# A change to a kernel

A Trainium2 kernel in Tile. Each change is traced through the code before it is run; then its result is given, and at the end why.

## The inputs

From the reference program:

~~~python
D_MODEL = 1024
BATCH = 1
SEQ = 512
DEPTH = 2
N_META = 16
CHUNK = 64
N_PAD = CHUNK - N_META
GDN_HEADS = D_MODEL // 128
GDN_DK = 128
GDN_DV = 128
GDN_QK = GDN_HEADS * GDN_DK
GDN_V = GDN_HEADS * GDN_DV
CONV_K = 5
CONV_DIM = 2 * GDN_QK + GDN_V
RET_HEADS = D_MODEL // 256
RET_DK = 256
RET_DV = 512
RET_QK = RET_HEADS * RET_DK
RET_V = RET_HEADS * RET_DV
ROPE_BASE = 10000.0
FFN_HIDDEN = -(-8 * D_MODEL // (3 * 256)) * 256
SPLIT_SIZES = (CONV_DIM, GDN_V, 2 * GDN_HEADS, 2 * GDN_HEADS, RET_QK, RET_QK, RET_V, RET_V, D_MODEL, D_MODEL)
N_IN = CONV_DIM + GDN_V + 4 * GDN_HEADS + 2 * RET_QK + 2 * RET_V + 2 * D_MODEL
EPS = 1e-6
kernel_name = "hybrid_gdn_retention_encoder"
_drawn_inputs = setup_inputs
def setup_inputs(seed: int = 0) -> dict:
    key = jax.random.key(seed)
    ks = jax.random.split(key, 20)
    f32 = jnp.float32
    def dense(k, shape, fan_in):
        return jax.random.normal(k, shape, f32) * (fan_in ** -0.5)
    def gain(k, shape):
        return 1.0 + 0.02 * jax.random.normal(k, shape, f32)
    x = jax.random.normal(ks[0], (BATCH, SEQ, D_MODEL), f32)
    meta_tokens = jax.random.normal(ks[1], (N_META, D_MODEL), f32)
    norm_mix = gain(ks[2], (DEPTH, D_MODEL))
    w_in = dense(ks[3], (DEPTH, D_MODEL, N_IN), D_MODEL)
    conv_w = dense(ks[4], (DEPTH, CONV_K, CONV_DIM), CONV_K)
    gdn_a_log = jnp.log(jax.random.uniform(ks[5], (DEPTH, 2, GDN_HEADS), f32, 1.0, 16.0))
    dt = jnp.exp(jax.random.uniform(ks[6], (DEPTH, 2, GDN_HEADS), f32, math.log(1e-3), math.log(1e-1)))
    gdn_dt_bias = dt + jnp.log(-jnp.expm1(-dt))
    gdn_norm = gain(ks[7], (DEPTH, GDN_DV))
    base_logit = jnp.log(2.0 ** (5.0 + jnp.arange(RET_HEADS, dtype=f32)) - 1.0)
    ret_decay_logit = base_logit + 0.1 * jax.random.normal(ks[8], (DEPTH, 2, RET_HEADS), f32)
    w_up_a = dense(ks[9], (DEPTH, GDN_V, D_MODEL), GDN_V)
    w_up_b = dense(ks[10], (DEPTH, RET_V, D_MODEL), RET_V)
    w_out = dense(ks[11], (DEPTH, D_MODEL, D_MODEL), D_MODEL)
    norm_ffn = gain(ks[12], (DEPTH, D_MODEL))
    w_ffn_in = dense(ks[13], (DEPTH, D_MODEL, 2 * FFN_HIDDEN), D_MODEL)
    w_ffn_out = dense(ks[14], (DEPTH, FFN_HIDDEN, D_MODEL), FFN_HIDDEN)
    norm_final = gain(ks[15], (D_MODEL,))
    return {"x": x, "meta_tokens": meta_tokens, "norm_mix": norm_mix, "w_in": w_in, "conv_w": conv_w,
            "gdn_a_log": gdn_a_log, "gdn_dt_bias": gdn_dt_bias, "gdn_norm": gdn_norm,
            "ret_decay_logit": ret_decay_logit, "w_up_a": w_up_a, "w_up_b": w_up_b, "w_out": w_out,
            "norm_ffn": norm_ffn, "w_ffn_in": w_ffn_in, "w_ffn_out": w_ffn_out, "norm_final": norm_final}
def setup_inputs(seed=0):
    import zlib
    import numpy as np
    out = dict(_drawn_inputs(seed))
    spreads = {}
    factors = {'gdn_norm': 5.774, 'norm_ffn': 2.815, 'norm_final': 2.862}
    for name, (base, spread) in spreads.items():
        noise = np.random.default_rng([zlib.crc32(name.encode()), seed]).standard_normal(out[name].shape)
        drawn = base * np.exp(spread * noise) if base else spread * noise
        out[name] = __import__('jax').numpy.asarray(drawn.astype(out[name].dtype))
    for name, factor in factors.items():
        out[name] = (out[name] * factor).astype(out[name].dtype)
    return out
~~~

## The kernel

This version passes the check below.

~~~python
from contextlib import ExitStack
import numpy as np
import concourse.bass as bass
import concourse.tile as tile
from concourse import mybir
from concourse._compat import with_exitstack
F32 = mybir.dt.float32
F32R = mybir.dt.float32r
AF = mybir.ActivationFunctionType
ALU = mybir.AluOpType
AX = mybir.AxisListType
PSUM = bass.MemoryType.PSUM
DRAM = bass.MemoryType.DRAM
P = 128
D = 1024
KT = D // P
NM = 16
SEQ = 512
L = NM + SEQ
NC = 4
NCH = NC + 1
DEPTH = 2
H = 8
RH = 4
DV = 512
FFN = 2816
FT = FFN // P
EPS = 1e-6
SW = L + 400
NA = 80.0
NB = 100.0
NL = 75.0
GF = 2
VERB = False
DC = 'sync'
DS = 'sync'
DL = 'gpsimd'
UB = 5
TB = 4
TCKW = dict(schedule_with_timeline_sim=True)
PRI = 300
WB = (2, 3)
C_Z, C_AB, C_QB, C_KB, C_VB, C_GB, C_GA, C_GT = 3072, 4096, 4128, 5152, 6176, 8224, 10272, 11296
def host_constants():
    j = np.arange(P)[:, None]
    i = np.arange(P)[None, :]
    f = np.float32
    big = f(-30000.0)
    blk = j // 32
    half = 64
    inv = 10000.0 ** (-np.arange(P, dtype=np.float64) / P)
    ang = inv[:, None] * np.arange(L, dtype=np.float64)[None, :]
    rel = (np.arange(SW)[None, :] - 400) - j
    cols = {
        "ident": np.eye(P),
        "ones": np.ones((P, P)),
        "triF": (j <= i) * 1.0,
        "triB": (j >= i) * 1.0,
        "maskF": np.where(i >= j, 0.0, big),
        "maskB": np.where(i <= j, 0.0, big),
        "lvF": ((j // half == i // half) & (blk % 2 == 1) & ((i // 32) % 2 == 0)) * 1.0,
        "lvB": ((j // half == i // half) & (blk % 2 == 0) & ((i // 32) % 2 == 1)) * 1.0,
        "bm": (blk == np.arange(4)[None, :]) * 1.0,
        "cos": np.cos(ang),
        "sin": np.sin(ang),
        "rel": rel,
    }
    off, n = {}, 0
    for k, v in cols.items():
        off[k] = (n, v.shape[1])
        n += v.shape[1]
    a = np.concatenate([np.asarray(v, f) for v in cols.values()], axis=1)
    return np.ascontiguousarray(a), off
CONST, COFF = host_constants()
def bc(ap, shape):
    return ap.to_broadcast(shape)
@with_exitstack
def trunk(ctx: ExitStack, tc: tile.TileContext, x, meta, norm_mix, w_in, conv_w, a_log, dt_bias, gdn_norm,
          ret_logit, w_up_a, w_up_b, w_out, norm_ffn, w_ffn_in, w_ffn_out, norm_final, constd, out):
    nc = tc.nc
    cp = ctx.enter_context(tc.tile_pool(name="cp", bufs=1))
    dp = ctx.enter_context(tc.tile_pool(name="dp", bufs=1, space=DRAM))
    wp = ctx.enter_context(tc.tile_pool(name="wp", bufs=2))
    xp = ctx.enter_context(tc.tile_pool(name="xp", bufs=1))
    tp = ctx.enter_context(tc.tile_pool(name="tp", bufs=TB))
    pmm = ctx.enter_context(tc.tile_pool(name="pmm", bufs=2, space=PSUM))
    pmx = ctx.enter_context(tc.tile_pool(name="pmx", bufs=2, space=PSUM))
    pmc = ctx.enter_context(tc.tile_pool(name="pmc", bufs=4, space=PSUM))
    def mm(o, l, r, start=True, stop=True):
        nc.tensor.matmul(o, lhsT=l, rhs=r, start=start, stop=stop)
    def stt(o, a, s, b, op0, op1, eng=None):
        (eng or nc.vector).scalar_tensor_tensor(out=o, in0=a, scalar=s, in1=b, op0=op0, op1=op1)
    def tt(o, a, b, op, eng=None):
        (eng or nc.vector).tensor_tensor(out=o, in0=a, in1=b, op=op)
    def ts(o, a, s, op, eng=None, s2=None, op2=None):
        kw = {} if op2 is None else {"op1": op2}
        (eng or nc.vector).tensor_scalar(out=o, in0=a, scalar1=s, scalar2=s2, op0=op, **kw)
    def act(o, a, f, **kw):
        nc.scalar.activation(o, a, f, **kw)
    def tmp(name="t"):
        return tp.tile([P, L + 4], F32, name=name, tag="t")
    def ctmp(name="u"):
        return tp.tile([P, L + 4], F32, name=name, tag="u", bufs=UB)
    def pt(name="px"):
        return pmx.tile([P, 512], F32, name=name, tag="mx")
    def ct(name="pc"):
        return pmc.tile([P, 512], F32, name=name, tag="mc")
    MUL, ADD, SUB, MIN = ALU.mult, ALU.add, ALU.subtract, ALU.min
    cst = {}
    for k in ("ident", "ones", "triF", "triB", "maskF", "maskB", "lvF", "lvB", "bm", "cos", "sin"):
        o, n = COFF[k]
        cst[k] = cp.tile([P, n], F32, name="c_" + k)
        nc.sync.dma_start(cst[k], constd[:, o:o + n])
    ident, ones = cst["ident"], cst["ones"]
    biasc = cp.tile([P, 4], F32, name="biasc")
    nc.vector.memset(biasc[:, 0:1], EPS)
    nc.vector.memset(biasc[:, 1:2], 4 * 256 * EPS)
    nc.vector.memset(biasc[:, 2:3], 4 * 128 * EPS * 4 * EPS)
    cw = cp.tile([P, DEPTH, 120], F32, name="cw")
    for l in range(DEPTH):
        raw = tp.tile([120, P], F32, name="cwr", tag="t")
        nc.sync.dma_start(raw, conv_w[l].rearrange("t (i p) -> (t i) p", p=P))
        ps = pt()
        nc.tensor.transpose(ps[:, :120], raw, ident[:120, :120])
        nc.vector.tensor_copy(cw[:, l, :], ps[:, :120])
    gain = cp.tile([P, 42], F32, name="gain")
    raw = tp.tile([42, P], F32, name="gr", tag="t")
    nc.sync.dma_start(raw[0:16, :], norm_mix.rearrange("l (i p) -> (l i) p", p=P))
    nc.sync.dma_start(raw[16:32, :], norm_ffn.rearrange("l (i p) -> (l i) p", p=P))
    nc.sync.dma_start(raw[32:40, :], norm_final.rearrange("(i p) -> i p", p=P))
    nc.sync.dma_start(raw[40:42, :], gdn_norm)
    ps = pt()
    nc.tensor.transpose(ps[:, :42], raw, ident[:42, :42])
    nc.vector.tensor_copy(gain, ps[:, :42])
    prm = cp.tile([P, 80], F32, name="prm")
    nc.sync.dma_start(prm[:, 0:32], a_log.rearrange("l d h -> (l d h)").partition_broadcast(P))
    nc.sync.dma_start(prm[:, 32:64], dt_bias.rearrange("l d h -> (l d h)").partition_broadcast(P))
    nc.sync.dma_start(prm[:, 64:80], ret_logit.rearrange("l d h -> (l d h)").partition_broadcast(P))
    def softplus(o, z, n):
        t = [tp.tile([P, 80], F32, name=f"sp{q}", tag="u", bufs=UB)[:, :n] for q in range(4)]
        y, s, s2, q = t
        act(y, z, AF.Abs)
        act(y, y, AF.Exp, scale=-1.0)
        ts(s, y, 2.0, ADD)
        nc.vector.reciprocal(s, s)
        tt(s, s, y, MUL)
        tt(s2, s, s, MUL)
        ts(q, s2, 1.0 / 15.0, MUL)
        for k in (13, 11, 9, 7, 5, 3):
            stt(q, q, 1.0 / k, s2, ADD, MUL)
        stt(q, q, 1.0, s, ADD, MUL)
        ts(s, z, 0.0, ALU.max)
        stt(o, q, 2.0, s, MUL, ADD)
    nea = cp.tile([P, 32], F32, name="nea")
    act(nea, prm[:, 0:32], AF.Exp)
    ts(nea, nea, -1.0, MUL)
    lg = cp.tile([P, 16], F32, name="lg")
    ts(lg, prm[:, 64:80], -1.0, MUL)
    softplus(lg, lg, 16)
    lgn = cp.tile([P, 16], F32, name="lgn")
    nc.vector.tensor_copy(lgn, lg)
    ts(lg, lg, -1.0, MUL)
    hd = dp.tile([KT, P, L], F32, name="hd")
    def split(hi, lo, src):
        nc.scalar.copy(hi, src)
        tt(lo, src, hi.bitcast(F32), SUB)
    def weights(src, c0, kt=8):
        with tc.high_priority(offset=PRI):
            raw = wp.tile([P, 8, P], F32, name="wraw", tag="wraw", bufs=WB[0])
            nc.sync.dma_start(raw[:, :kt], src[:, c0:c0 + P].rearrange("(k p) c -> p k c", p=P))
            hi = wp.tile([P, 8, P], F32R, name="whi", tag="whi", bufs=WB[1])
            lo = wp.tile([P, 8, P], F32R, name="wlo", tag="wlo", bufs=WB[1])
            split(hi[:, :kt], lo[:, :kt], raw[:, :kt])
        return hi, lo
    def mm3(ps, w, xh, xl, kt, n0, n, first=True, last=True, k0=0):
        hi, lo = w
        for k in range(kt):
            a, b = xh(k0 + k)[:, n0:n0 + n], xl(k0 + k)[:, n0:n0 + n]
            mm(ps[:, :n], hi[:, k, :], a, start=first and k == 0, stop=False)
            mm(ps[:, :n], hi[:, k, :], b, start=False, stop=False)
            mm(ps[:, :n], lo[:, k, :], a, start=False, stop=last and k == kt - 1)
    FULL = [(0, 264), (264, 264)]
    TAIL = [(NM, 512)]
    def rsqrt(dst, src, scale, bias):
        act(dst, src, AF.Ln, scale=scale, bias=bias)
        act(dst, dst, AF.Exp, scale=-0.5)
    def norm(hs, g0, halves):
        t0 = halves[0][0]
        accs = tmp("nacc")
        for i in range(KT):
            sq = accs if i == 0 else tmp("nsq")
            act(sq[:, t0:L], hs[i][:, t0:L], AF.Square)
            if i:
                tt(accs[:, t0:L], accs[:, t0:L], sq[:, t0:L], ADD)
        rs = tmp("nrs")
        for n0, n in halves:
            ps = pt("nps")
            mm(ps[:, :n], ones, accs[:, n0:n0 + n])
            rsqrt(rs[:, n0:n0 + n], ps[:, :n], 1.0 / D, biasc[:, 0:1])
        xh, xl = [], []
        for i in range(KT):
            xn = tmp("nxn")
            stt(xn[:, t0:L], hs[i][:, t0:L], gain[:, g0 + i:g0 + i + 1], rs[:, t0:L], MUL, MUL)
            a = xp.tile([P, L], F32R, name="xh", tag="xh", bufs=8)
            b = xp.tile([P, L], F32R, name="xl", tag="xl", bufs=8)
            split(a[:, t0:L], b[:, t0:L], xn[:, t0:L])
            xh.append(a)
            xl.append(b)
        return xh, xl
    with tc.tile_pool(name="ip", bufs=1) as ip:
        xt = ip.tile([P, NC, D], F32, name="xt")
        nc.sync.dma_start(xt, x[0].rearrange("(c p) d -> p c d", p=P))
        mt = ip.tile([NM, D], F32, name="mt")
        nc.sync.dma_start(mt, meta)
        hs = []
        for i in range(KT):
            h = ip.tile([P, L], F32, name="h0", tag="h0", bufs=8)
            ps = pt()
            for c in range(NC):
                nc.tensor.transpose(ps[:, c * P:(c + 1) * P], xt[:, c, i * P:(i + 1) * P], ident)
            nc.vector.tensor_copy(h[:, NM:L], ps)
            ps = pt()
            nc.tensor.transpose(ps[:, 0:NM], mt[:, i * P:(i + 1) * P], ident[:NM, :NM])
            nc.scalar.copy(h[:, 0:NM], ps[:, 0:NM])
            nc.sync.dma_start(hd[i], h)
            hs.append(h)
        xn = norm(hs, 0, FULL)
    for l in range(DEPTH):
        xn = layer(tc, nc, locals(), l, xn)
def layer(tc, nc, env, l, xn):
    (x, cp, dp, wp, xp, tp, mm, stt, tt, ts, act, tmp, ctmp, pt, ct, pmm, cst, ident, ones, biasc, cw, gain, prm, softplus,
     nea, lg, lgn, hd, split, weights, mm3, FULL, TAIL, rsqrt, norm, constd, out, w_in, w_up_a, w_up_b, w_out,
     w_ffn_in, w_ffn_out, MUL, ADD, SUB, MIN) = (env[k] for k in (
        "x", "cp", "dp", "wp", "xp", "tp", "mm", "stt", "tt", "ts", "act", "tmp", "ctmp", "pt", "ct", "pmm", "cst", "ident", "ones",
        "biasc", "cw", "gain", "prm", "softplus", "nea", "lg", "lgn", "hd", "split", "weights", "mm3", "FULL", "TAIL",
        "rsqrt", "norm", "constd", "out", "w_in", "w_up_a", "w_up_b", "w_out", "w_ffn_in", "w_ffn_out",
        "MUL", "ADD", "SUB", "MIN"))
    last = l == DEPTH - 1
    tail = TAIL if last else FULL
    t0 = NM if last else 0
    W = w_in[l]
    def acc(tiles):
        return lambda k: tiles[k]
    def project(src, c0, nt, xs, halves, consume, kts=(8,)):
        xh, xl = xs
        for t in range(nt):
            pss = [pmm.tile([P, 512], F32, name="mmps", tag="mm") for _ in halves]
            k0 = 0
            for j, kt in enumerate(kts):
                w = weights(src[k0 * P:(k0 + kt) * P], c0 + t * P, kt)
                for (n0, n), ps in zip(halves, pss):
                    mm3(ps, w, acc(xh), acc(xl), kt, n0, n, first=j == 0, last=j == len(kts) - 1, k0=k0)
                k0 += kt
            for (n0, n), ps in zip(halves, pss):
                consume(t, n0, n, ps[:, :n])
    od_a = dp.tile([H, P, L], F32, name="od_a", tag="od_a", bufs=2)
    od_b = dp.tile([16, P, L], F32, name="od_b", tag="od_b", bufs=2)
    zd = dp.tile([H, P, L], F32, name="zd", tag="zd", bufs=2)
    gd = dp.tile([16, P, L], F32, name="gd", tag="gd", bufs=2)
    msd = dp.tile([12, L], F32, name="msd", tag="msd", bufs=2)
    rsd = dp.tile([12, L], F32, name="rsd", tag="rsd", bufs=2)
    mixctx = ExitStack()
    sp = mixctx.enter_context(tc.tile_pool(name=f"sp{l}", bufs=1))
    gp = mixctx.enter_context(tc.tile_pool(name=f"gp{l}", bufs=2))
    rp = mixctx.enter_context(tc.tile_pool(name=f"rp{l}", bufs=1))
    g = sp.tile([P, 80], F32, name="g")
    beta = sp.tile([P, 2, NCH, H], F32, name="beta")
    gc = sp.tile([P, 2, NCH, H], F32, name="gc")
    gt = sp.tile([P, 2, NCH, H], F32, name="gt")
    negc = sp.tile([P, 2, NCH, H], F32, name="negc")
    sS = sp.tile([P, 2, NCH, H], F32, name="sS")
    eS = sp.tile([P, 2, NCH, H], F32, name="eS")
    grow = dp.tile([16, L], F32, name="grow", tag="grow", bufs=2)
    def scalars():
        ab = ctmp("ab")
        def consume(t, n0, n, ps):
            nc.vector.tensor_copy(ab[0:32, n0:n0 + n], ps[0:32])
        project(W, C_AB, 1, xn, FULL, consume)
        ps = ct("abt")
        for c in range(NC):
            nc.tensor.transpose(ps[:, c * 32:(c + 1) * 32], ab[0:32, NM + c * P:NM + (c + 1) * P], ident[:32, :32])
        nc.tensor.transpose(ps[0:NM, P:P + 32], ab[0:32, 0:NM], ident[:32, :32])
        abt = tp.tile([P, NCH, 2, 16], F32, name="abt", tag="t")
        nc.vector.memset(abt[:, NC], 0.0)
        nc.vector.tensor_copy(abt[:, 0:NC].rearrange("p c s h -> p (c s h)"), ps[:, 0:P])
        nc.vector.tensor_copy(abt[0:NM, NC].rearrange("p s h -> p (s h)"), ps[0:NM, P:P + 32])
        z = tp.tile([P, 80], F32, name="zz", tag="t")
        tt(z.rearrange("p (c h) -> p c h", c=NCH), abt[:, :, 0, :],
           bc(prm[:, 32 + 16 * l:48 + 16 * l].unsqueeze(1), [P, NCH, 16]), ADD)
        softplus(g, z, 80)
        g3 = g.rearrange("p (c h) -> p c h", c=NCH)
        tt(g3, g3, bc(nea[:, 16 * l:16 * l + 16].unsqueeze(1), [P, NCH, 16]), MUL)
        bsrc = abt[:, :, 1, :].rearrange("p c (d h) -> p d c h", d=2)
        for d in range(2):
            act(beta[:, d], bsrc[:, d], AF.Tanh, scale=0.5)
        ts(beta, beta, 0.5, MUL, s2=0.5, op2=ADD)
        g4 = g.rearrange("p (c d h) -> p d c h", c=NCH, d=2)
        ps = ct("gcps")
        tri = (cst["triF"], cst["triB"])
        for d in range(2):
            mm(ps[:, d * 32:(d + 1) * 32], tri[d], g4[:, d, 0:NC])
            mm(ps[:, 64 + d * 40:64 + d * 40 + 32], ones, g4[:, d, 0:NC])
            mm(ps[:, 64 + d * 40 + 32:64 + d * 40 + 40], ones[0:NM, :], g4[0:NM, d, NC])
            mm(ps[0:NM, 144 + d * 8:152 + d * 8], tri[d][0:NM, 0:NM], g4[0:NM, d, NC])
        nc.vector.memset(gc[:, :, NC], 0.0)
        nc.vector.tensor_copy(gc[:, :, 0:NC], ps[:, 0:64].rearrange("p (d c h) -> p d c h", d=2, c=NC))
        nc.vector.tensor_copy(gc[0:NM, :, NC], ps[0:NM, 144:160].rearrange("p (d h) -> p d h", d=2))
        nc.vector.tensor_copy(gt.rearrange("p d c h -> p (d c h)"), ps[:, 64:144])
        act(negc, gc, AF.Exp)
        ts(negc, negc, -1.0, MUL)
        tt(sS, gt, gc, SUB)
        act(sS, sS, AF.Exp)
        act(eS, gt, AF.Exp)
        for d in range(2):
            ps = ct("grps")
            nc.tensor.transpose(ps[0:32, 0:P], gc[:, d, 0:NC], ident)
            nc.tensor.transpose(ps[0:8, P:P + NM], gc[0:NM, d, NC], ident[:NM, :NM])
            gr = tp.tile([32, P + NM], F32, name="gr", tag="u", bufs=UB)
            nc.vector.tensor_copy(gr[:, 0:P], ps[0:32, 0:P])
            nc.vector.tensor_copy(gr[0:8, P:], ps[0:8, P:P + NM])
            for c in range(NC):
                getattr(nc, DC).dma_start(grow[d * 8:d * 8 + 8, NM + c * P:NM + (c + 1) * P], gr[c * 8:c * 8 + 8, 0:P])
            getattr(nc, DC).dma_start(grow[d * 8:d * 8 + 8, 0:NM], gr[0:8, P:])
    def tok(c):
        return (NM + c * P, P) if c < NC else (0, NM)
    def gdn_front(h, st):
        hh = h % 2
        qk = gp.tile([P, 2, L], F32, name="qk", tag="qk", bufs=2)
        v2 = ctmp("v2")
        for s in range(3):
            xc = ctmp("xc")
            nc.gpsimd.memset(xc[:, 0:2], 0.0)
            nc.gpsimd.memset(xc[:, L + 2:L + 4], 0.0)
            def consume(t, n0, n, ps):
                nc.scalar.copy(xc[:, 2 + n0:2 + n0 + n], ps)
            yield from units(W, s * 1024 + h * P, 1, xn, FULL, consume)
            ac = ctmp("ac")
            i = s * 8 + h
            ts(ac[:, :L], xc[:, 0:L], cw[:, l, i:i + 1], MUL)
            for t in range(1, 5):
                stt(ac[:, :L], xc[:, t:t + L], cw[:, l, t * 24 + i:t * 24 + i + 1], ac[:, :L], MUL, ADD)
            th = xc[:, :L]
            act(th, ac[:, :L], AF.Tanh, scale=0.5)
            stt(qk[:, s] if s < 2 else v2[:, :L], th, 1.0, ac[:, :L], ADD, MUL)
        q, k = qk[:, 0], qk[:, 1]
        ktok = gp.tile([P, NCH, P], F32, name="ktok", tag="ktok", bufs=2)
        vtok = gp.tile([P, NCH, P], F32, name="vtok", tag="vtok", bufs=2)
        pm = ct("kvm")
        for s, (src, dst) in enumerate(((k, ktok), (v2, vtok))):
            ps = ct("kvt")
            for c in range(NC):
                n0, n = tok(c)
                nc.tensor.transpose(ps[:, c * P:(c + 1) * P], src[:, n0:n0 + n], ident)
            nc.tensor.transpose(pm[0:NM, s * P:(s + 1) * P], src[:, 0:NM], ident)
            nc.scalar.copy(dst[:, 0:NC].rearrange("p c d -> p (c d)"), ps)
        nc.vector.tensor_copy(ktok[0:NM, NC], pm[0:NM, 0:P])
        nc.vector.tensor_copy(vtok[0:NM, NC], pm[0:NM, P:2 * P])
        ssk = st["ssk"]
        sq = ctmp("ksq")
        tt(sq[:, 0:512], ktok[:, 0:NC].rearrange("p c d -> p (c d)"), ktok[:, 0:NC].rearrange("p c d -> p (c d)"), MUL)
        nc.vector.tensor_reduce(out=ssk[:, hh, 0:NC], in_=sq[:, 0:512].rearrange("p (c d) -> p c d", c=NC), op=ADD, axis=AX.X)
        tt(sq[0:NM, 0:P], ktok[0:NM, NC], ktok[0:NM, NC], MUL)
        nc.vector.tensor_reduce(out=ssk[0:NM, hh, NC:NCH], in_=sq[0:NM, 0:P], op=ADD, axis=AX.X)
        st[h] = dict(q=q, k=k, ktok=ktok, vtok=vtok)
    def gdn_products(h, st):
        s = st[h]
        hh = h % 2
        q, k = s["q"], s["k"]
        kk, kq, km = ct("kk"), ct("kq"), ct("km")
        for c in range(NCH):
            n0, n = tok(c)
            a = kk[:, c * P:(c + 1) * P] if c < NC else km[0:NM, 0:NM]
            b = kq[:, c * P:(c + 1) * P] if c < NC else km[0:NM, NM:2 * NM]
            mm(a, k[:, n0:n0 + n], k[:, n0:n0 + n])
            mm(b, k[:, n0:n0 + n], q[:, n0:n0 + n])
        yield 0.4
        s["gr"], s["N"], s["P"], s["Pm"] = [], [], [], []
        cn = st["cn"]
        for d in range(2):
            gr = gp.tile([P, L], F32, name="gcr", tag="gcr", bufs=4)
            getattr(nc, DC).dma_start(gr, grow[d * 8 + h:d * 8 + h + 1, :].partition_broadcast(P))
            dd = tp.tile([P, NC, P], F32, name="dd", tag="u", bufs=UB)
            dm = gp.tile([NM, NM], F32, name="dm", tag="dm", bufs=2)
            mk = cst["maskF"] if d == 0 else cst["maskB"]
            for c in range(NCH):
                n0, n = tok(c)
                o = dd[:, c] if c < NC else dm
                stt(o, gr[0:n, n0:n0 + n], gc[0:n, d, c, h:h + 1], mk[0:n, 0:n], SUB, MIN)
            act(dd, dd, AF.Exp)
            act(dm, dm, AF.Exp)
            yield 1.6
            N = gp.tile([P, NC, P], F32, name="N", tag="NQ", bufs=8)
            Nm = gp.tile([32, 32], F32, name="Nm", tag="Nm", bufs=4)
            nc.vector.memset(Nm, 0.0)
            Pt = gp.tile([P, NC, P], F32, name="P", tag="P", bufs=4)
            Pm = gp.tile([NM, NM], F32, name="Pm", tag="Pm", bufs=6)
            for c in range(NC):
                stt(N[:, c], kk[:, c * P:(c + 1) * P], cn[:, d, c, hh:hh + 1], dd[:, c], MUL, MUL)
            stt(Nm[0:NM, 0:NM], km[0:NM, 0:NM], cn[0:NM, d, NC, hh:hh + 1], dm, MUL, MUL)
            yield 1.3
            j = hh * 2 + d
            src, srcm = N, Nm
            if d == 1:
                src = tp.tile([P, NC, P], F32, name="NT", tag="u", bufs=UB)
                nc.vector.transpose(src.rearrange("p c d -> p (c d)"), N.rearrange("p c d -> p (c d)"))
                srcm = gp.tile([32, 32], F32, name="NmT", tag="NmT", bufs=2)
                nc.vector.transpose(srcm, Nm)
            nd = dp.tile([P, NC, P], F32, name="nd", tag="nd", bufs=8)
            getattr(nc, DC).dma_start(nd, src)
            w0 = st["w0"]
            for c in range(NC):
                base = nd[:, c, :]
                blocks = bass.AP(base.tensor, base.offset, [[32 * NC * P + 32, 4], [NC * P, 32], [1, 32]])
                getattr(nc, DC).dma_start(w0[j * 16 + c * 4:j * 16 + c * 4 + 4, :].rearrange("b (r i) -> b r i", r=32), blocks)
            ndm = dp.tile([32, 32], F32, name="ndm", tag="ndm", bufs=8)
            getattr(nc, DC).dma_start(ndm, srcm)
            getattr(nc, DC).dma_start(w0[64 + j:65 + j, :], ndm.rearrange("r i -> (r i)").unsqueeze(0))
            tt(Pt.rearrange("p c d -> p (c d)"), kq, dd.rearrange("p c d -> p (c d)"), MUL)
            tt(Pm, km[0:NM, NM:2 * NM], dm, MUL)
            s["gr"].append(gr)
            s["N"].append(N)
            s["P"].append(Pt)
            s["Pm"].append(Pm)
            yield 1.2
    def gdn_decayed(h, st):
        s = st[h]
        for d in range(2):
            gr = s["gr"][d]
            act(gr, gr, AF.Exp)
            tt(gr, gr, s["q"], MUL)
        for c in range(NCH):
            n = tok(c)[1]
            vt = s["vtok"][0:n, c]
            ts(vt, vt, st["nk"][0:n, c, h % 2:h % 2 + 1], MUL)
        yield 2.2
    def gdn_solve(st):
        w0 = st["w0"]
        w3 = w0.rearrange("p (r i) -> p r i", r=32)
        nc.gpsimd.memset(w0[:, 0:1024:33], 1.0)
        for q in range(30, 0, -1):
            n = 31 - q
            t = gp.tile([68, 256], F32, name="st", tag="st", bufs=2)[:, :q * n].rearrange("p (j i) -> p j i", j=q)
            tt(t, bc(w3[:, 0:q, q:q + 1], [68, q, n]), bc(w3[:, q:q + 1, q + 1:32], [68, q, n]), MUL)
            tt(w3[:, 0:q, q + 1:32], w3[:, 0:q, q + 1:32], t, ADD)
            if q % 2:
                yield 1.05
        xd = dp.tile([68, 1024], F32, name="xd", tag="xd", bufs=2)
        getattr(nc, DC).dma_start(xd, w0)
        st["xd"] = xd
        yield 4.0
    def gdn_levels(h, d, st):
        s = st[h]
        j = (h % 2) * 2 + d
        xd = st["xd"]
        N = s["N"][d]
        qc = gp.tile([P, NC, 32], F32, name="qc", tag="qc", bufs=4)
        base = xd[j * 16:j * 16 + 16, :]
        getattr(nc, DC).dma_start(qc, bass.AP(base.tensor, base.offset, [[32, P], [4096, NC], [1, 32]]))
        A = gp.tile([P, NC, P], F32, name="QT", tag="NQ", bufs=8)
        B = gp.tile([P, NC, P], F32, name="QT2", tag="NQ", bufs=8)
        for c in range(NC):
            tt(A[:, c].rearrange("p (b i) -> p b i", b=4), bc(qc[:, c].unsqueeze(1), [P, 4, 32]),
               bc(cst["bm"].unsqueeze(2), [P, 4, 32]), MUL)
        ps = ct("tq")
        for c in range(NC):
            nc.tensor.transpose(ps[:, c * P:(c + 1) * P], A[:, c], ident)
        nc.scalar.copy(B.rearrange("p c d -> p (c d)"), ps)
        yield 1.0
        Q, T = (A, B) if d == 0 else (B, A)
        fl = lambda a: a.rearrange("p c d -> p (c d)")
        lv = cst["lvF"] if d == 0 else cst["lvB"]
        ps = ct("lvy")
        for c in range(NC):
            mm(ps[:, c * P:(c + 1) * P], N[:, c], T[:, c])
        Y = tp.tile([P, NC, P], F32, name="Y", tag="u", bufs=UB)
        tt(Y, ps.rearrange("p (c d) -> p c d", c=NC), bc(lv.unsqueeze(1), [P, NC, P]), MUL)
        yield 0.8
        lo, hi = slice(0, 64), slice(64, 128)
        a, b = (lo, hi) if d == 0 else (hi, lo)
        p1, p2 = ct("lvt"), ct("lvq")
        for c in range(NC):
            mm(p1[a, c * 64:(c + 1) * 64], Q[a, c, a], Y[a, c, a])
            mm(p2[:, c * P:(c + 1) * P], Y[:, c], Q[:, c])
        tt(T[a, :, a], T[a, :, a], p1[a, 0:256].rearrange("p (c d) -> p c d", c=NC), ADD)
        tt(fl(Q), fl(Q), p2, ADD)
        yield 1.3
        ps = ct("l64")
        for c in range(NC):
            mm(ps[b, c * 64:(c + 1) * 64], N[a, c, b], T[a, c, a])
        Y2 = gp.tile([P, NC, 64], F32, name="Y2", tag="Y2", bufs=2)
        nc.scalar.copy(Y2[b], ps[b, 0:256].rearrange("p (c d) -> p c d", c=NC))
        yield 0.7
        ps = ct("l64b")
        for c in range(NC):
            mm(ps[a, c * 64:(c + 1) * 64], Y2[b, c], Q[b, c, b])
        nc.vector.tensor_copy(Q[a, :, b], ps[a, 0:256].rearrange("p (c d) -> p c d", c=NC))
        Qm = gp.tile([NM, NM], F32, name="Qm", tag="Qm", bufs=6)
        mb = xd[64 + j:65 + j, :]
        if d == 0:
            getattr(nc, DC).dma_start(Qm, bass.AP(mb.tensor, mb.offset, [[32, NM], [1, NM]]))
        else:
            with nc.allow_non_contiguous_dma(reason="16 x 16 block, transposed"):
                getattr(nc, DC).dma_start(Qm, bass.AP(mb.tensor, mb.offset, [[1, NM], [32, NM]]))
        s["Q%d" % d], s["Qm%d" % d] = Q, Qm
        yield 0.7
    ORDER = ([NC, 0, 1, 2, 3], [3, 2, 1, 0, NC])
    def gdn_scan(hs, st):
        S = {}
        begun = set()
        for step in range(NCH):
            combos = []
            for h in hs:
                for d in range(2):
                    c = ORDER[d][step]
                    dead = last and c == NC
                    end = step == NCH - 1
                    if not (end and dead):
                        combos.append((h, d, c, dead, end) + tok(c))
            rs, xs = {}, {}
            for h, d, c, dead, end, n0, n in combos:
                s = st[h]
                if (h, d) not in S:
                    rs[h, d] = s["vtok"][0:n, c]
                    continue
                ps = ct("ks")
                mm(ps[0:n, 0:P], s["k"][:, n0:n0 + n], S[h, d])
                r = gp.tile([P, P], F32, name="r", tag="r", bufs=4)[0:n]
                stt(r, ps[0:n, 0:P], negc[0:n, d, c, h:h + 1], s["vtok"][0:n, c], MUL, ADD)
                rs[h, d] = r
                yield 0.35
            for h, d, c, dead, end, n0, n in combos:
                s, hh = st[h], h % 2
                ps = ct("yy")
                Q = s["Q%d" % d][:, c] if c < NC else s["Qm%d" % d]
                mm(ps[0:n, 0:P], Q, rs[h, d])
                xx = gp.tile([P, 2, P], F32, name="xx", tag="xx", bufs=4)
                if not end:
                    act(xx[0:n, 1], ps[0:n, 0:P], AF.Copy, scale=st["cs"][0:n, d, c, hh:hh + 1])
                if not dead:
                    ts(xx[0:n, 0], ps[0:n, 0:P], st["cc"][0:n, d, c, hh:hh + 1], MUL)
                xs[h, d] = xx
                yield 0.5
            for h, d, c, dead, end, n0, n in combos:
                s, xx, prev = st[h], xs[h, d], S.get((h, d))
                if not end:
                    p2 = ct("sn")
                    mm(p2[:, 0:P], s["ktok"][0:n, c], xx[0:n, 1])
                    S2 = gp.tile([P, P], F32, name="S", tag="S", bufs=8)
                    if prev is None:
                        nc.vector.tensor_copy(S2, p2[:, 0:P])
                    else:
                        stt(S2, prev, eS[:, d, c, h:h + 1], p2[:, 0:P], MUL, ADD)
                    S[h, d] = S2
                if not dead:
                    po = ct("oo")
                    Pt = s["P"][d][:, c] if c < NC else s["Pm"][d]
                    if prev is not None:
                        mm(po[:, 0:n], prev, s["gr"][d][:, n0:n0 + n], stop=False)
                    mm(po[:, 0:n], xx[0:n, 0], Pt, start=prev is None)
                    o = s["o"][:, n0:n0 + n]
                    if (h, c) in begun:
                        tt(o, o, po[:, 0:n], ADD)
                    else:
                        nc.scalar.copy(o, po[:, 0:n])
                        begun.add((h, c))
                yield 0.6
    def mean_square(row, sq, scale, bias):
        ms = ctmp("ms")[0:1]
        for n0, n in tail:
            ps = ct("oms")
            mm(ps[0:1, :n], ones[:, 0:1], sq[:, n0:n0 + n])
            ts(ms[:, n0:n0 + n], ps[0:1, :n], scale, MUL, s2=bias, op2=ADD)
        getattr(nc, DS).dma_start(msd[row:row + 1, t0:L], ms[:, t0:L])
    def gdn_out(h, st):
        s = st[h]
        o, q = s["o"], s["q"]
        getattr(nc, DS).dma_start(od_a[h, :, t0:L], o[:, t0:L])
        sq, q2 = ctmp("osq"), ctmp("q2")
        act(sq[:, t0:L], o[:, t0:L], AF.Square)
        act(q2[:, t0:L], q[:, t0:L], AF.Square)
        stt(sq[:, t0:L], q2[:, t0:L], 128.0 * 128.0 * EPS, sq[:, t0:L], MUL, ADD)
        yield 1.0
        mean_square(h, sq, 4.0 / 128.0, 4 * 128 * EPS * 4 * EPS)
        yield 1.0
    def gated(dst):
        def consume(t, n0, n, ps):
            th = tp.tile([P, 512], F32, name="gth", tag="th", bufs=2)
            act(th[:, :n], ps, AF.Tanh, scale=0.5)
            stt(dst[:, n0:n0 + n], th[:, :n], 1.0, ps, ADD, MUL)
        return consume
    def gdn_begin(gi, st):
        hs = (2 * gi, 2 * gi + 1)
        st["ssk"] = gp.tile([P, 2, NCH], F32, name="ssk", tag="ssk")
        nc.vector.memset(st["ssk"], 0.0)
        st["w0"] = gp.tile([68, 1024], F32, name="w0", tag="w0", bufs=1)
        for h in hs:
            yield from gdn_front(h, st)
            st[h]["o"] = gp.tile([P, L], F32, name="oacc", tag="oacc", bufs=2)
            if gi == 0 and h == 0:
                scalars()
    def gdn_chain(gi, st):
        hs = (2 * gi, 2 * gi + 1)
        nk = gp.tile([P, NCH, 2], F32, name="nk", tag="nk")
        ssv = st["ssk"].rearrange("p h c -> p c h")
        rk = gp.tile([P, NCH, 2], F32, name="rk", tag="rk")
        ts(rk, ssv, 4 * EPS, ADD)
        act(nk, rk, AF.Ln)
        act(nk, nk, AF.Exp, scale=0.5)
        ts(nk, nk, 0.5, MUL)
        nc.vector.reciprocal(rk, rk)
        cc = gp.tile([P, 2, NCH, 2], F32, name="cc", tag="cc")
        cs = gp.tile([P, 2, NCH, 2], F32, name="cs", tag="cs")
        for d in range(2):
            tt(cc[:, d], beta[:, d, :, 2 * gi:2 * gi + 2], rk, MUL)
            tt(cs[:, d], cc[:, d], sS[:, d, :, 2 * gi:2 * gi + 2], MUL)
        cn = gp.tile([P, 2, NCH, 2], F32, name="cn", tag="cn")
        ts(cn, cc, -1.0, MUL)
        st.update(nk=nk, cc=cc, cs=cs, cn=cn)
        yield 1.0
        for h in hs:
            yield from gdn_products(h, st)
        for h in hs:
            yield from gdn_decayed(h, st)
        yield from gdn_solve(st)
        for h in hs:
            gens = [gdn_levels(h, d, st) for d in range(2)]
            for stage in range(5):
                for gen in gens:
                    yield next(gen)
            for gen in gens:
                gen.close()
        yield from gdn_scan(hs, st)
        for pair in zip(*[gdn_out(h, st) for h in hs]):
            yield sum(pair)
    def retention(h):
        strip = rp.tile([P, SW], F32, name="strip", tag="strip")
        o0 = COFF["rel"][0]
        nc.sync.dma_start(strip, constd[:, o0:o0 + SW])
        for a0 in (0, SW // 2):
            sl = slice(a0, a0 + SW // 2)
            u = tmp("su")[:, 0:SW // 2]
            ts(u, strip[:, sl], lgn[:, 8 * l + 4 + h:8 * l + 5 + h], MUL)
            stt(strip[:, sl], strip[:, sl], lg[:, 8 * l + h:8 * l + h + 1], u, MUL, MIN)
        act(strip, strip, AF.Exp)
        tt(strip[:, 400:400 + P], strip[:, 400:400 + P], ident, ADD)
        rot = []
        for s, (c0, hv) in enumerate(((C_QB, tail), (C_KB, FULL))):
            pre = [tmp("rp0"), tmp("rp1")]
            def consume(t, n0, n, ps):
                nc.scalar.copy(pre[t][:, n0:n0 + n], ps)
            yield from units(W, c0 + h * 256, 2, xn, hv, consume)
            r = rp.tile([P, 2, L], F32, name="rot", tag="rot", bufs=2)
            u = tmp("ru")
            sl = slice(hv[0][0], L)
            cos, sin = cst["cos"][:, sl], cst["sin"][:, sl]
            tt(r[:, 0, sl], pre[0][:, sl], cos, MUL)
            tt(u[:, sl], pre[1][:, sl], sin, MUL)
            tt(r[:, 0, sl], r[:, 0, sl], u[:, sl], SUB)
            u = tmp("ru")
            tt(r[:, 1, sl], pre[0][:, sl], sin, MUL)
            tt(u[:, sl], pre[1][:, sl], cos, MUL)
            tt(r[:, 1, sl], r[:, 1, sl], u[:, sl], ADD)
            rot.append(r)
        q, k = rot
        for hz in (2 * h, 2 * h + 1):
            z = tmp("z")
            yield from units(W, C_Z + hz * P, 1, xn, tail, gated(z))
            getattr(nc, DS).dma_start(zd[hz, :, t0:L], z[:, t0:L])
        pr = []
        for c in range(NCH):
            m0, m = tok(c)
            o = rp.tile([P, L], F32, name="pr", tag="pr", bufs=5)
            base = 400 - m0
            for n0, n in tail:
                ps = pt("rs")
                for e in range(2):
                    mm(ps[0:m, :n], k[:, e, m0:m0 + m], q[:, e, n0:n0 + n], start=e == 0, stop=e == 1)
                tt(o[0:m, n0:n0 + n], ps[0:m, :n], strip[0:m, base + n0:base + n0 + n], MUL)
            pr.append(o)
            yield 1.8
        sqa = rp.tile([P, L], F32, name="rsq", tag="rsq", bufs=1)
        for dv in range(4):
            vc = tmp("rvc")
            def consume(t, n0, n, ps):
                nc.scalar.copy(vc[:, n0:n0 + n], ps)
            yield from units(W, C_VB + h * DV + dv * P, 1, xn, FULL, consume)
            vt = rp.tile([P, NCH, P], F32, name="rv", tag="rv", bufs=2)
            ps = pt("rvt")
            for c in range(NC):
                n0, n = tok(c)
                nc.tensor.transpose(ps[:, c * P:(c + 1) * P], vc[:, n0:n0 + n], ident)
            nc.scalar.copy(vt[:, 0:NC], ps.rearrange("p (c d) -> p c d", c=NC))
            pm = pt("rvm")
            nc.tensor.transpose(pm[0:NM, 0:P], vc[:, 0:NM], ident)
            nc.scalar.copy(vt[0:NM, NC], pm[0:NM, 0:P])
            gs = tmp("rg")
            yield from units(W, C_GB + h * DV + dv * P, 1, xn, tail, gated(gs))
            o = tmp("ro")
            sq = sqa if dv == 0 else tmp("rsq2")
            for n0, n in tail:
                ps = pt("rpv")
                for c in range(NCH):
                    m = tok(c)[1]
                    mm(ps[:, :n], vt[0:m, c], pr[c][0:m, n0:n0 + n], start=c == 0, stop=c == NCH - 1)
                act(sq[:, n0:n0 + n], ps[:, :n], AF.Square)
                tt(o[:, n0:n0 + n], ps[:, :n], gs[:, n0:n0 + n], MUL)
            getattr(nc, DS).dma_start(od_b[h * 4 + dv, :, t0:L], o[:, t0:L])
            if dv:
                tt(sqa[:, t0:L], sqa[:, t0:L], sq[:, t0:L], ADD)
            yield 4.5
        mean_square(H + h, sqa, 4.0 / DV, 4 * 256 * EPS)
    def merge_gates(i0, i1):
        for i in range(i0, i1):
            th = tmp("mg")
            def consume(t, n0, n, ps):
                act(th[:, n0:n0 + n], ps, AF.Tanh, scale=0.5)
            yield from units(W, C_GA + i * P, 1, xn, tail, consume)
            getattr(nc, DS).dma_start(gd[i, :, t0:L], th[:, t0:L])
    def units(src, c0, nt, xs, halves, consume):
        for t in range(nt):
            project(src, c0 + t * P, 1, xs, halves, lambda _, n0, n, ps: consume(t, n0, n, ps))
            yield 5.4
    def weave(a, na, b, nb):
        i = j = 0.0
        live = True
        for y in b:
            j += y
            while live and i * nb < j * na:
                x = next(a, None)
                live = x is not None
                i += x or 0.0
        for x in a:
            i += x
        if VERB and l == 0:
            print("weave", i, na, j, nb)
    for gi in range(4):
        st = {}
        weave(merge_gates(GF * gi, GF * gi + GF), GF * 5.4, gdn_begin(gi, st), 32.0)
        weave(gdn_chain(gi, st), NA, retention(gi), NB if gi < 3 else NL)
    mixctx.close()
    bpool = tc.tile_pool(name=f"bp{l}", bufs=1, reuse_waits="tile")
    bp = bpool.__enter__()
    def inverse_roots(r0, n):
        r = tp.tile([8, L], F32, name="ir", tag="u", bufs=UB)[0:n]
        getattr(nc, DL).dma_start(r[:, t0:L], msd[r0:r0 + n, t0:L])
        rsqrt(r[:, t0:L], r[:, t0:L], 1.0, 0.0)
        getattr(nc, DL).dma_start(rsd[r0:r0 + n, t0:L], r[:, t0:L])
    def spread(row):
        r = ctmp("rs")
        getattr(nc, DL).dma_start(r[:, t0:L], rsd[row:row + 1, t0:L].partition_broadcast(P))
        return r
    def split_tile(o):
        a = bp.tile([P, L], F32R, name="oh", tag="f", bufs=44)
        b = bp.tile([P, L], F32R, name="ol", tag="f", bufs=44)
        split(a[:, t0:L], b[:, t0:L], o[:, t0:L])
        return a, b
    def load_a():
        inverse_roots(0, 8)
        res = []
        for h in range(H):
            o, z, rs = tmp("lo"), ctmp("lz"), spread(h)
            getattr(nc, DL).dma_start(o[:, t0:L], od_a[h, :, t0:L])
            getattr(nc, DL).dma_start(z[:, t0:L], zd[h, :, t0:L])
            stt(o[:, t0:L], o[:, t0:L], gain[:, 40 + l:41 + l], rs[:, t0:L], MUL, MUL)
            tt(o[:, t0:L], o[:, t0:L], z[:, t0:L], MUL)
            res.append(split_tile(o))
        return [x[0] for x in res], [x[1] for x in res]
    def load_b():
        inverse_roots(8, 4)
        res = []
        for i in range(16):
            if i % 4 == 0:
                rs = spread(8 + i // 4)
            o = tmp("lo")
            getattr(nc, DL).dma_start(o[:, t0:L], od_b[i, :, t0:L])
            tt(o[:, t0:L], o[:, t0:L], rs[:, t0:L], MUL)
            res.append(split_tile(o))
        return [x[0] for x in res], [x[1] for x in res]
    oa = load_a()
    for _ in merge_gates(4 * GF, 16):
        pass
    ms = []
    for i in range(4):
        gts, mt = [], []
        for t in range(2):
            gt_ = tmp("ga")
            getattr(nc, DL).dma_start(gt_[:, t0:L], gd[2 * i + t, :, t0:L])
            gts.append(gt_)
            mt.append(bp.tile([P, L], F32, name="mrg", tag="mrg", bufs=8))
        def consume(t, n0, n, ps):
            stt(mt[t][:, n0:n0 + n], gts[t][:, n0:n0 + n], 1.0, ps, ADD, MUL)
        project(w_up_a[l], i * 256, 2, oa, tail, consume)
        ms += mt
    ob = load_b()
    mh, ml = [], []
    for i in range(8):
        gt_ = tmp("gb")
        getattr(nc, DL).dma_start(gt_[:, t0:L], gd[8 + i, :, t0:L])
        y = tmp("yb")
        def consume(t, n0, n, ps):
            stt(y[:, n0:n0 + n], gt_[:, n0:n0 + n], 1.0, ps, ADD, MUL)
        project(w_up_b[l], i * P, 1, ob, tail, consume, (8, 8))
        tt(y[:, t0:L], y[:, t0:L], ms[i][:, t0:L], ADD)
        a = xp.tile([P, L], F32R, name="xh", tag="xh", bufs=8)
        b = xp.tile([P, L], F32R, name="xl", tag="xl", bufs=8)
        split(a[:, t0:L], b[:, t0:L], y[:, t0:L])
        mh.append(a)
        ml.append(b)
    def residual(src, kts, xs, nxt):
        hs = []
        for i in range(8):
            h = tmp("hold")
            nc.sync.dma_start(h[:, t0:L], hd[i, :, t0:L])
            hn = bp.tile([P, L], F32, name="hn", tag="mrg", bufs=8)
            def consume(t, n0, n, ps):
                stt(hn[:, n0:n0 + n], ps, 0.5, h[:, n0:n0 + n], MUL, ADD)
            project(src, i * P, 1, xs, tail, consume, kts)
            if nxt:
                nc.sync.dma_start(hd[i, :, t0:L], hn[:, t0:L])
            hs.append(hn)
        return hs
    hs = residual(w_out[l], (8,), (mh, ml), True)
    x2 = norm(hs, 16 + 8 * l, tail)
    fh, fl_ = [], []
    for i in range(FT):
        gate = tmp("fg")
        project(w_ffn_in[l], i * P, 1, x2, tail, gated(gate))
        f = tmp("ff")
        def consume(t, n0, n, ps):
            tt(f[:, n0:n0 + n], gate[:, n0:n0 + n], ps, MUL)
        project(w_ffn_in[l], FFN + i * P, 1, x2, tail, consume)
        a, b = split_tile(f)
        fh.append(a)
        fl_.append(b)
    hs = residual(w_ffn_out[l], (8, 8, 6), (fh, fl_), not last)
    if not last:
        xn = norm(hs, 8 * (l + 1), FULL)
        bpool.__exit__(None, None, None)
        return xn
    accs = tmp("facc")
    for i in range(KT):
        sq = accs if i == 0 else tmp("fsq")
        act(sq[:, t0:L], hs[i][:, t0:L], AF.Square)
        if i:
            tt(accs[:, t0:L], accs[:, t0:L], sq[:, t0:L], ADD)
    rs = tmp("frs")
    ps = pt("fps")
    mm(ps, ones, accs[:, NM:L])
    rsqrt(rs[:, NM:L], ps, 1.0 / D, biasc[:, 0:1])
    fin = []
    for i in range(KT):
        stt(hs[i][:, t0:L], hs[i][:, t0:L], gain[:, 32 + i:33 + i], rs[:, t0:L], MUL, MUL)
    for c in range(NC):
        for j in range(2):
            ot = tp.tile([P, 512], F32, name="ot", tag="t")
            ps = pt("ops")
            for i in range(4):
                nc.tensor.transpose(ps[:, i * P:(i + 1) * P], hs[4 * j + i][:, NM + c * P:NM + (c + 1) * P], ident)
            (nc.scalar.copy if j else nc.vector.tensor_copy)(ot, ps)
            nc.sync.dma_start(out[0, c * P:(c + 1) * P, j * 512:(j + 1) * 512], ot)
    bpool.__exit__(None, None, None)
    return None
_INS = ["x", "meta_tokens", "norm_mix", "w_in", "conv_w", "gdn_a_log", "gdn_dt_bias", "gdn_norm", "ret_decay_logit",
        "w_up_a", "w_up_b", "w_out", "norm_ffn", "w_ffn_in", "w_ffn_out", "norm_final"]
def kernel(**inputs):
    import concourse.bacc as bacc
    from concourse.bass_utils import run_bass_kernel_spmd as run
    nc = bacc.Bacc("TRN2", target_bir_lowering=False, num_devices=1)
    arrays, args = {}, []
    given = [(n, np.ascontiguousarray(inputs[n])) for n in _INS] + [("const", CONST)]
    for name, a in given:
        arrays[f"in_{name}_dram"] = a
        args.append(nc.dram_tensor(f"in_{name}_dram", a.shape, mybir.dt.from_np(a.dtype), kind="ExternalInput").ap())
    args.append(nc.dram_tensor("out_0_dram", (1, SEQ, D), F32, kind="ExternalOutput").ap())
    with tile.TileContext(nc) as tc:
        trunk(tc, *args)
    r = run(nc, [arrays], core_ids=[0])
    return r.results[0]["out_0_dram"]
~~~

## The check

Each version is built for the chip and then run in the instruction-level simulator with its race detector on. The run must end, and the outputs must be finite and agree with the reference within bounds. A version can fail by a data race, a semaphore race, a deadlock, NaN or inf, wrong values, a read of memory that it has not written, or a refusal by the build. The simulator fills memory that was never written with NaN and refuses most reads of bytes that still belong to an earlier tile. Tile gives a tile its slot at its first write; tiles of one tag take their slots in the order in which the code first writes them, while other ready work may be reordered; a deadlock over slots is found when the kernel is built.

## Change 1, to the kernel above

~~~diff
--- before.py
+++ after.py
@@ -28,13 +28,13 @@
 EPS = 1e-6
 SW = L + 400
 NA = 80.0
-NB = 100.0
-NL = 75.0
+NB = 90.0
+FR = 0.9
 GF = 2
-VERB = False
+VERB = True
 DC = 'sync'
 DS = 'sync'
-DL = 'gpsimd'
+DL = 'sync'
 UB = 5
 TB = 4
 TCKW = dict(schedule_with_timeline_sim=True)
@@ -261,8 +261,8 @@
     rsd = dp.tile([12, L], F32, name="rsd", tag="rsd", bufs=2)
     mixctx = ExitStack()
     sp = mixctx.enter_context(tc.tile_pool(name=f"sp{l}", bufs=1))
+    rp = mixctx.enter_context(tc.tile_pool(name=f"rp{l}", bufs=1))
     gp = mixctx.enter_context(tc.tile_pool(name=f"gp{l}", bufs=2))
-    rp = mixctx.enter_context(tc.tile_pool(name=f"rp{l}", bufs=1))
     g = sp.tile([P, 80], F32, name="g")
     beta = sp.tile([P, 2, NCH, H], F32, name="beta")
     gc = sp.tile([P, 2, NCH, H], F32, name="gc")
@@ -632,7 +632,7 @@
         yield from gdn_scan(hs, st)
         for pair in zip(*[gdn_out(h, st) for h in hs]):
             yield sum(pair)
-    def retention(h):
+    def retention(h, filler):
         strip = rp.tile([P, SW], F32, name="strip", tag="strip")
         o0 = COFF["rel"][0]
         nc.sync.dma_start(strip, constd[:, o0:o0 + SW])
@@ -662,10 +662,7 @@
             tt(r[:, 1, sl], r[:, 1, sl], u[:, sl], ADD)
             rot.append(r)
         q, k = rot
-        for hz in (2 * h, 2 * h + 1):
-            z = tmp("z")
-            yield from units(W, C_Z + hz * P, 1, xn, tail, gated(z))
-            getattr(nc, DS).dma_start(zd[hz, :, t0:L], z[:, t0:L])
+        yield from filler
         pr = []
         for c in range(NCH):
             m0, m = tok(c)
@@ -720,26 +717,46 @@
         for t in range(nt):
             project(src, c0 + t * P, 1, xs, halves, lambda _, n0, n, ps: consume(t, n0, n, ps))
             yield 5.4
+    def z_gates(h0, h1):
+        for h in range(h0, h1):
+            z = tmp("z")
+            yield from units(W, C_Z + h * P, 1, xn, tail, gated(z))
+            getattr(nc, DS).dma_start(zd[h, :, t0:L], z[:, t0:L])
     def weave(a, na, b, nb):
         i = j = 0.0
-        live = True
-        for y in b:
+        while j < nb:
+            y = next(b, None)
+            if y is None:
+                break
             j += y
-            while live and i * nb < j * na:
+            while a is not None and i * nb * FR < j * na:
                 x = next(a, None)
-                live = x is not None
-                i += x or 0.0
-        for x in a:
+                if x is None:
+                    a = None
+                    break
+                i += x
+        for x in a or ():
             i += x
         if VERB and l == 0:
             print("weave", i, na, j, nb)
+    def filling():
+        for h in range(3):
+            yield from retention(h, z_gates(2 * h, 2 * h + 2))
+        yield from z_gates(6, 8)
+        yield from merge_gates(4 * GF, 14)
+    fill = filling()
     for gi in range(4):
         st = {}
-        weave(merge_gates(GF * gi, GF * gi + GF), GF * 5.4, gdn_begin(gi, st), 32.0)
-        weave(gdn_chain(gi, st), NA, retention(gi), NB if gi < 3 else NL)
+        weave(gdn_begin(gi, st), 32.0, merge_gates(GF * gi, GF * gi + GF), GF * 5.4)
+        weave(gdn_chain(gi, st), NA, fill, NB)
+    for _ in fill:
+        pass
+    for _ in retention(3, merge_gates(14, 16)):
+        pass
     mixctx.close()
-    bpool = tc.tile_pool(name=f"bp{l}", bufs=1, reuse_waits="tile")
-    bp = bpool.__enter__()
+    bctx = ExitStack()
+    b0 = bctx.enter_context(tc.tile_pool(name=f"b0{l}", bufs=1, reuse_waits="tile"))
+    bp = bctx.enter_context(tc.tile_pool(name=f"bp{l}", bufs=1, reuse_waits="tile"))
     def inverse_roots(r0, n):
         r = tp.tile([8, L], F32, name="ir", tag="u", bufs=UB)[0:n]
         getattr(nc, DL).dma_start(r[:, t0:L], msd[r0:r0 + n, t0:L])
@@ -749,9 +766,10 @@
         r = ctmp("rs")
         getattr(nc, DL).dma_start(r[:, t0:L], rsd[row:row + 1, t0:L].partition_broadcast(P))
         return r
-    def split_tile(o):
-        a = bp.tile([P, L], F32R, name="oh", tag="f", bufs=44)
-        b = bp.tile([P, L], F32R, name="ol", tag="f", bufs=44)
+    def split_tile(o, low=False):
+        pool, tag, n = (b0, "f0", 18) if low else (bp, "f", 26)
+        a = pool.tile([P, L], F32R, name="oh", tag=tag, bufs=n)
+        b = pool.tile([P, L], F32R, name="ol", tag=tag, bufs=n)
         split(a[:, t0:L], b[:, t0:L], o[:, t0:L])
         return a, b
     def load_a():
@@ -774,11 +792,9 @@
             o = tmp("lo")
             getattr(nc, DL).dma_start(o[:, t0:L], od_b[i, :, t0:L])
             tt(o[:, t0:L], o[:, t0:L], rs[:, t0:L], MUL)
-            res.append(split_tile(o))
+            res.append(split_tile(o, 5 <= i < 14))
         return [x[0] for x in res], [x[1] for x in res]
     oa = load_a()
-    for _ in merge_gates(4 * GF, 16):
-        pass
     ms = []
     for i in range(4):
         gts, mt = [], []
@@ -829,13 +845,13 @@
         def consume(t, n0, n, ps):
             tt(f[:, n0:n0 + n], gate[:, n0:n0 + n], ps, MUL)
         project(w_ffn_in[l], FFN + i * P, 1, x2, tail, consume)
-        a, b = split_tile(f)
+        a, b = split_tile(f, i < 9)
         fh.append(a)
         fl_.append(b)
     hs = residual(w_ffn_out[l], (8, 8, 6), (fh, fl_), not last)
     if not last:
         xn = norm(hs, 8 * (l + 1), FULL)
-        bpool.__exit__(None, None, None)
+        bctx.close()
         return xn
     accs = tmp("facc")
     for i in range(KT):
@@ -858,7 +874,7 @@
                 nc.tensor.transpose(ps[:, i * P:(i + 1) * P], hs[4 * j + i][:, NM + c * P:NM + (c + 1) * P], ident)
             (nc.scalar.copy if j else nc.vector.tensor_copy)(ot, ps)
             nc.sync.dma_start(out[0, c * P:(c + 1) * P, j * 512:(j + 1) * 512], ot)
-    bpool.__exit__(None, None, None)
+    bctx.close()
     return None
 _INS = ["x", "meta_tokens", "norm_mix", "w_in", "conv_w", "gdn_a_log", "gdn_dt_bias", "gdn_norm", "ret_decay_logit",
         "w_up_a", "w_up_b", "w_out", "norm_ffn", "w_ffn_in", "w_ffn_out", "norm_final"]
~~~

### Trace

**Step 1. The hunks in order.**
- Constants: `NB` 100 to 90, `NL` gone, `FR = 0.9` new, `VERB` on, `DL` from 'gpsimd' to 'sync'.
- Pool order: `rp` opens before `gp`; tags and sizes are unchanged.
- `retention(h, filler)`: the z loop over `zd` becomes `yield from filler`.
- New `z_gates`, rewritten `weave`, new `filling`. The driver loop swaps the arguments of the first weave and keeps `fill` alive over four groups; retention(3) runs after it.
- `bpool` becomes `b0` plus `bp`; tag "f" with 44 slots becomes "f0" with 18 and "f" with 26.
- `split_tile(o, low)`: callers pass `5 <= i < 14` and `i < 9`. The standalone `merge_gates(4 * GF, 16)` after `load_a` goes.
- Closing is by `bctx.close()`.

**Step 2. Constants and names.** `NL` was read only in the old weave call, which is gone. `VERB` only prints. `FR` is read in `weave`. `DL` serves plain loads, a partition broadcast and the `rsd` store, with no cast and no accumulate, so an HWDGE queue may issue them. An ordering question remains: `rsd` is stored and then reloaded on the same queue. The Trainium skill's DMA page says that one queue does not order such a pair, and that the completion semaphore does. These are tile accesses of `rsd`, so the dependency tracking supplies the wait.

**Step 3. Space and slots of the late pools.** One [P, 528] tile is 2112 bytes. Before: 44 × 2112 + 8 × 2112 = 109824. After: 18 × 2112 = 38016 for `b0`, and 26 × 2112 + 16896 = 71808 for `bp`; the sum is again 109824. The mix pools keep their total too.

Slot trips: `load_a` takes 16 of "f". `load_b` with i = 0..4 takes 10 more, which makes 26. i = 5..13 takes 18 of "f0". i = 14, 15 takes 4 of "f" again, which need `oa` slots. The last readers of `oa` are the `w_up_a` projects, written before `load_b`, so those slots can come free. In the FFN, i = 0..8 takes 18 of "f0" and i = 9..21 takes 13 × 2 = 26 of "f". All 44 fit while `residual` reads them. No cycle appears.

**Step 4. Can a suspended `fill` starve tag "t" (4 slots)?** `fill` can now stop in mid-retention while the next group's `merge_gates` allocates "mg". The worst stop is inside the rotary projection, with `pre[0]` and `pre[1]` live. At a `vc`, `gs` or `z` stop one tile is live. "mg" adds one, so at most 3 are live in that weave. `abt` and `zz` belong to gi = 0, before `fill` has started; with one "mg" live that is also 3. Slots are not bound to a strict rotation: `norm` keeps `accs` while seven "nsq" tiles pass through the same tag. That leaves room.

**Step 5. PSUM.** `gdn_products` holds `kk`, `kq`, `km` over yields, three of the four "mc" slots. The retention's `mean_square` may run between and takes "mc" one at a time, releasing each after `ts`. Tag "mx" is never held over a yield: each `ps` in the `pr` loop is read before `yield 1.8`. Every `project` consumes its "mm" tiles before its caller yields. Eight banks in all, as before.

**Step 6. Is each z row still stored?** `filling` runs `z_gates(2h, 2h+2)` for h = 0, 1, 2 and then `z_gates(6, 8)`, which gives rows 0..7. `for _ in fill: pass` drains whatever is left, so a stop after a projection still reaches its `dma_start(zd...)`. `merge_gates(8, 14)` is in the same generator, and rows 14, 15 come through retention(3), also drained. Rows 8..15 of `gd` are written.

**Step 7. Does the first weave drain its second generator?** The call is `weave(gdn_begin(gi, st), 32.0, merge_gates(GF * gi, GF * gi + GF), GF * 5.4)`. So b is `merge_gates` and nb = 2 × 5.4 = 10.8. By hand for gi = 0:
- j = 0 < 10.8. `next(b)` allocates `th`, projects i = 0, and stops at `yield 5.4` inside `units`. j = 5.4. The inner loop runs `a` while i × 10.8 × 0.9 < 5.4 × 32, so up to i ≈ 17.8.
- j = 5.4 < 10.8. `next(b)` resumes behind `yield from units`, issues `dma_start(gd[0, :, t0:L], ...)`, projects i = 1 into a new `th`, and stops at its yield. j = 10.8. `a` runs to i ≈ 35.6 or to its end.
- `while j < nb`: 5.4 + 5.4 and 2 × 5.4 are both an exact doubling, so 10.8 < 10.8 is false. The loop ends.

Then `for x in a or ():` drains only `a`. Nothing resumes `b`, whose only reference is this call's parameter. Its next statement would be `getattr(nc, DS).dma_start(gd[i, :, t0:L], th[:, t0:L])` for i = 1, and it is never traced. The old `for y in b:` went on to exhaustion and old `for x in a` drained the other argument, so both trailing stores were issued there.

The same counts hold for gi = 1, 2, 3: rows 2, 4, 6 are stored and rows 3, 5, 7 are not. In layer 1 the same four rows are missing.

**Step 8. Does another writer cover rows 1, 3, 5, 7?** `gd` is written only in `merge_gates`. The other calls cover 8..13 and 14..15. The removed standalone call covered 8..15. No writer exists for the odd rows below 8.

**Step 9. Who reads them?** After `load_a`, `getattr(nc, DL).dma_start(gt_[:, t0:L], gd[2 * i + t, :, t0:L])` with i = 0, t = 1 reads row 1 of layer 0's `gd`, a DRAM tile with nothing written there. `stt(mt[t]..., gts[t]..., 1.0, ps, ADD, MUL)` then puts it into the merged activations. In layer 0 those bytes have the NaN fill, so if the load were let through, NaN would follow into `mrg`, `y` and the output. No schedule avoids the read, because the store does not exist.

**Step 10. The second weave and the pool reuse.** Its b is `fill`, drained later, and its a is `gdn_chain`, drained by `for x in a or ()`. So the only orphan is the merge generator. `b0` and `bp` lie over the old `sp`, `rp` and `gp` bytes with the same `reuse_waits="tile"` that the single pool had; the builder's code for that is not printed.

**Step 11. Weighing.** Slots, space and PSUM close. The certain fault is the missing store of `gd` rows 1, 3, 5 and 7. It is met first as the layer 0 load of `gd[1]`, memory that was never written. The NaN is the consequence of that read and ranks second, as the other name the same event could be given. Forecast: the build succeeds, and the run fails at the read of unwritten `gd` bytes.

Verdict before the run: it reads memory that it has not written, or goes out of bounds (chance of passing: 3 in 100).

### Result

The version produced NaN or inf.

~~~text
NonfiniteError: gd_336 has 67584 nan elements, 100%
~~~

## Trying a fix

Step 7 found it: the first weave leaves the odd-row stores untraced. The message's 67584 elements are 128 × 528, one `gd` row, wholly NaN; `gd[1]` is likely. Draining belongs at the call, because `weave` must leave `fill` suspended between groups.

~~~diff
--- before.py
+++ after.py
@@ -748,5 +748,8 @@
     for gi in range(4):
         st = {}
-        weave(gdn_begin(gi, st), 32.0, merge_gates(GF * gi, GF * gi + GF), GF * 5.4)
+        gates = merge_gates(GF * gi, GF * gi + GF)
+        weave(gdn_begin(gi, st), 32.0, gates, GF * 5.4)
+        for _ in gates:
+            pass
         weave(gdn_chain(gi, st), NA, fill, NB)
     for _ in fill:
~~~

Each group now resumes `gates` to its end, so rows 1, 3, 5 and 7 are stored in both layers before any load. The last `th` stays live through the rest of `gdn_begin`: with `abt` and `zz`, or with the two `pre` tiles of a suspended `fill`, that is three of four "t" slots. No space is added. What remains is a fault hidden behind the NaN, in the reordered pools or late slot reuse; none is visible. Chance of passing: 89 in 100.

The patched version passed the check.

The check passes, which confirms that the orphaned generators were the fault and that the forecast's hidden second fault did not show in simulation; the patched version was not run on a chip. `for _ in gates` cures it: the missing odd-row stores are now traced, after `gdn_begin` is exhausted. No part of the change is given up, and the code shows no other generator left with a needed statement untraced, since `fill` is drained later. One sentence before the run needs correcting: `abt` and `zz` are traced beside the first `th` of group 0, not the last. `scalars()` is reached when the inner loop resumes `gdn_begin` at i = 16.2, which is below 17.8. The bound of three "t" tiles stands.

## Why change 1 failed

The deciding rule comes from the code: statements after a generator's last yield run only if it is resumed. Before the change both arguments of `weave` were run to exhaustion, which protected the trailing stores. A budgeted `b` whose remaining statements are needed must be drained by its owner. The missing store was in the program itself, so a chip would gate with whatever DRAM held there (not run).

The trace in hindsight. Step 7 decided it, with its 10.8 < 10.8 stop and the orphaned store; Steps 8 and 9 found no other writer and the reader.

The outcome named in Step 11 was not the reported one: it forecast a failure "at the read of unwritten `gd` bytes" and ranked the NaN second, while the check gave NaN as the result.

Recounted, 5.4 × 32 / 9.72 is about 17.8, and 38016 + 71808 = 109824; both stand. The failing run got past the build, where a deadlock over slots is found, so it had no such deadlock. The patched version keeps the pools and the long-lived `fill`, which supports Steps 3 to 6 in simulation. Step 4's slot rotation is an inference, and Step 10 rests on unprinted builder code.

To carry over. When a change swaps a generator into an argument that is consumed up to a budget, count its resumes and check that every needed statement after the yield where the budget stops it is still reached, there or in a later drain. In this checker, a load of a never-stored DRAM tile row was reported as NaN.
